# A change to a kernel

A Trainium2 kernel in raw Bass. Each change is traced through the code before it is run; then its result is given, and at the end why.

## The inputs

From the reference program:

~~~python
D_MODEL = 2048
BATCH = 1
SEQ = 128
DEPTH = 1
DEC_BATCH = 1
DEC_SEQ = 512
PAST_LEN = 128
GRID_W = 64
N_HEADS = 12
HEAD_DIM = 128
D_ATTN = N_HEADS * HEAD_DIM
D_SSM = 512
SSM_GROUP = 16
N_GROUPS = D_SSM // SSM_GROUP
STATE_DIM = 64
D_MIX = D_ATTN + D_SSM
D_IN = 3 * D_ATTN + D_SSM
WIN_H = 8
WIN_W = 16
Q_COL_BLOCK = 16
K_COL_BLOCK = 32
N_COL_BLOCKS = GRID_W // Q_COL_BLOCK
CTX_Q_BLOCK = 128
N_EXPERTS = 16
EXPERT_FF = 1024
CAPACITY_FACTOR = 2
EPS = 1e-6
NEG_INF = -1e30
kernel_name = "hymba_natten_s5_ec_diffusion_step"
~~~

The reference program's inputs, by name, type and shape:

~~~text
x_prompt: float32 [1, 128, 2048]
x_sample: float32 [1, 512, 2048]
cache_k: float32 [1, 1, 128, 12, 128]
cache_v: float32 [1, 1, 128, 12, 128]
state_ssm_re: float32 [1, 1, 2, 32, 64]
state_ssm_im: float32 [1, 1, 2, 32, 64]
c: float32 [1, 2048]
c_ctx: float32 [2048]
w_ada: float32 [1, 2048, 12288]
b_ada: float32 [1, 12288]
norm1_g: float32 [1, 2048]
norm2_g: float32 [1, 2048]
w_in: float32 [1, 2048, 5120]
q_norm_g: float32 [1, 128]
k_norm_g: float32 [1, 128]
rel_pos_bias: float32 [1, 12, 15, 31]
ssm_a_re: float32 [1, 2, 32, 64]
ssm_a_im: float32 [1, 2, 32, 64]
ssm_log_dt: float32 [1, 2, 32]
ssm_b_re: float32 [1, 2, 32, 64, 16]
ssm_b_im: float32 [1, 2, 32, 64, 16]
ssm_c_re: float32 [1, 2, 32, 16, 64]
ssm_c_im: float32 [1, 2, 32, 16, 64]
ssm_d: float32 [1, 512]
w_glu: float32 [1, 512, 512]
b_glu: float32 [1, 512]
w_out: float32 [1, 2048, 2048]
w_router: float32 [1, 2048, 16]
w_expert_gate: float32 [1, 16, 2048, 1024]
w_expert_up: float32 [1, 16, 2048, 1024]
w_expert_down: float32 [1, 16, 1024, 2048]
~~~

## The kernel

This version passes the check below. Parts that the changes do not touch are left out, as marked.

~~~python
from contextlib import ExitStack, contextmanager
import math
import numpy as np
import concourse.bass as bass
from concourse import mybir
F32 = mybir.dt.float32
U32 = mybir.dt.uint32
ALU = mybir.AluOpType
ACT = mybir.ActivationFunctionType
AX = mybir.AxisListType.X
P = 128
D = 2048
KT = D // P
N_CTX = 128
N_LAT = 512
TOK = N_CTX + N_LAT
TT = TOK // P
GRID_W = 64
ROWS = N_LAT // GRID_W
HEADS = 12
HD = 128
D_ATTN = HEADS * HD
D_SSM = 512
STATE = 64
SSM_C = 16
MIX_T = (D_ATTN + D_SSM) // P
CHUNKS_M = D_SSM // P
QS = 4
EXPERTS = 16
FF = 1024
CAP_L = 2 * N_LAT // EXPERTS
CAP_C = 2 * N_CTX // EXPERTS
SLOTS = CAP_L + CAP_C
EPS = 1e-6
NEG = -1e30
RPB_W = 31
RPB_H = 15
SPAN = 7 * RPB_W + 32 + 16
RPB_PAD = 16
SEG = 32
NSEG = N_LAT // SEG
BANK = 512
ADA_MIX = 2 * D // BANK
assert ADA_MIX // 2 == TT - 1, "a tile of x after every two pieces"
ADA_LATE = 4 * D // (8 * CHUNKS_M)
KEY_START = [0, 64, 192, 256]
VARIANT = [0, 1, 1, 2]
BIAS_OFF = [16, 8, 0]
START = 12
RING_SLOTS = 8
class Chain:
    def __init__(self, eng, sem):
        self.eng, self.sem, self.base, self.k = eng, sem, 0, 0
    def mark(self, ins):
        ins.then_inc(self.sem, 1)
        self.k += 1
    def wait(self):
        self.eng.wait_ge(self.sem, self.base + self.k)
    def link(self, ins):
        self.mark(ins)
        self.wait()
    @contextmanager
    def body(self, i, per):
        start, self.base, self.k = self.base + self.k, self.base + self.k + i * per, 0
        yield
        assert self.k == per, (self.k, per)
        self.base, self.k = start, 0
    def passed(self, n):
        self.base = self.base + n
def trunk_step(nc, t, out):
    ctx = ExitStack()
    with ctx:
        def sb(name, shape, dt=F32):
            return ctx.enter_context(nc.sbuf_tensor(name, shape, dt))
        free = []
        def sem(name):
            return ctx.enter_context(nc.semaphore(name))
        def free_sem(name, start=START):
            s = sem(name)
            free.append((s, start))
            return s
        def apart(eng):
            eng.sem_inc(s_steps, 1)
        mod_d = nc.dram_tensor("mod_rows", (2, 6 * D), F32, kind="Internal").ap()
        h2_d = nc.dram_tensor("h2_rows", (TOK, D), F32, kind="Internal").ap()
        PS = ctx.enter_context(nc.psum_tensor("PS", [P, 8 * BANK], F32))
        def bank(b, n=BANK, at=0):
            return PS[:, b * BANK + at:b * BANK + at + n]
        consts = sb("consts", [P, 352])
# ... lines 90 to 111 left out
        def at(start):
            used[0] = start
        def take(n, parts=P):
            a = used[0]
            used[0] += n
            assert used[0] <= 31880, used[0]
            return work[0:parts, a:a + n]
# ... lines 119 to 121 left out
        BT = take(2048).rearrange("p (m d c l) -> p m (d c l)", m=4, d=2, c=2)
        CT = take(3072).rearrange("p (m d c l) -> p m d c l", m=4, d=2, c=3)
# ... lines 124 to 208 left out
        RING = RING_SLOTS
        w_ring = [work[:, i * 4096:(i + 1) * 4096] for i in range(RING - 1)] + [hT_[:, 6144:6144 + 4096]]
        gate2 = mixT_[0:SLOTS, 0:D]
        xs = [mixT_[0:SLOTS, D * (1 + i):D * (2 + i)] for i in range(2)]
        y_e = [mixT_[0:SLOTS, D * (3 + i):D * (4 + i)] for i in range(2)]
        xsT = [hT_[:, i * 1280:(i + 1) * 1280].rearrange("p (k s) -> p k s", k=KT) for i in range(2)]
        act_g = hT_[:, 2560:2560 + 8 * SLOTS]
        actT = [hT_[:, 3200 + i * 640:3840 + i * 640].rearrange("p (k s) -> p k s", k=8) for i in range(2)]
        s_eps = sem("s_eps")
        s_xsum = sem("s_xsum")
# ... lines 219 to 323 left out
        s_gate2 = sem("s_gate2")
        s_w = [sem(f"s_w{i}") for i in range(RING)]
        s_row = sem("s_row")
        s_row_to = sem("s_row_to")
        s_gath = [sem(f"s_gath{i}") for i in range(2)]
        s_xsT = sem("s_xsT")
        s_xsev = sem("s_xsev")
        s_used = free_sem("s_used")
        s_sg = sem("s_sg")
        s_hh = free_sem("s_hh")
        s_ye = free_sem("s_ye")
        s_scat = sem("s_scat")
        s_added = free_sem("s_added")
        s_cload = sem("s_cload")
        s_xss = sem("s_xss")
        s_finm = free_sem("s_finm")
        s_fin = sem("s_fin")
        s_dve = sem("s_dve")
        s_pool = sem("s_pool")
        s_biased = sem("s_biased")
        s_rsum = sem("s_rsum")
        s_rstd = sem("s_rstd")
        s_h2m = sem("s_h2m")
        y_out, new_k, new_v, st_re, st_im = (out[n] for n in ("y", "new_k", "new_v", "st_re", "st_im"))
        w_in_v = t["w_in"].rearrange("(k p) n -> p k n", p=P)
        w_ada_v = t["w_ada"].rearrange("(k p) n -> p k n", p=P)
        w_out_v = t["w_out"].rearrange("(k p) n -> p k n", p=P)
        w_gate_v = t["w_gate"].rearrange("e (p k) n -> p e k n", p=P)
        w_up_v = t["w_up"].rearrange("e (p k) n -> p e k n", p=P)
        w_down_v = t["w_down"].rearrange("e (k p) n -> p e k n", p=P)
        def done_gate_up(e):
            return 8 if isinstance(e, int) and e == 0 else 12 * e + 4
        def windows(a):
            if a == 4:
                return [(64, TT - 1, 0, P)]
            first = KEY_START[a]
            if first % P == 0:
                local = [(64, first // P, 0, P), (64 + P, first // P + 1, 0, P)]
            else:
                return [(0, first // P, 64, P), (P, first // P + 1, 0, P), (64 + 256, None, 0, P),
                        (2 * P, first // P + 2, 0, 64)]
            return local + [(64 + 256, None, 0, P)]
        def more_heads(g):
            return not isinstance(g, int) or g < HEADS - 1
        def heads_in_turn(eng, step):
            step(0, 0, 0, None)
            with eng.Fori(0, HEADS // 2 - 1) as i:
                step(2 * i + 1, 1, i, 2 * i)
                step(2 * i + 2, 0, i + 1, 2 * i + 1)
            step(HEADS - 1, 1, HEADS // 2 - 1, HEADS - 2)
            step(None, 0, None, HEADS - 1)
        block = ctx.enter_context(nc.Block())
        @block.sync
        def _(sp):
            for s, n in free:
                sp.sem_inc(s, n)
            sp.dma_start(consts[:, :], t["consts"]).then_inc(s_const, 16)
            with sp.Fori(0, ADA_MIX // 2) as i:
                for s in range(2):
                    n = 2 * i + s
                    sp.wait_ge(s_ada_mm, START + n - 1)
                    apart(sp)
                    sp.wait_ge(s_mod, START + n - 1)
                    apart(sp)
                    sp.dma_start(w_ada_ring[s], w_ada_v[:, :, bass.ds(n * BANK, BANK)]).then_inc(s_ada[s], 16)
                    sp.dma_start(b_ada_ring[s], t["b_ada"][:, bass.ds(n * BANK, BANK)].to_broadcast([2, BANK]))\
                        .then_inc(s_ada[s], 16)
            for s in range(2):
# ... lines 392 to 397 left out
            sp.wait_ge(s_tab, 1)
            with sp.Fori(0, CHUNKS_M) as m:
                sp.wait_ge(s_u, START + m)
                apart(sp)
# ... lines 402 to 410 left out
            def head_weights(h, s):
                for j in range(3):
                    sp.dma_start(w_qkv[s][:, :, j, :], w_in_v[:, :, bass.ds(h * P + j * D_ATTN, P)])\
                        .then_inc(s_wqkv[s], 16)
            def head_cache(h, s):
                sp.dma_start(kc_in[s], t["cache_k"][:, bass.ds(h * P, P)]).then_inc(s_cache[s], 16)
                sp.dma_start(vc[s], t["cache_v"][:, bass.ds(h * P, P)]).then_inc(s_cache[s], 16)
# ... lines 418 to 427 left out
            head_cache(1, 1)
            with sp.Fori(1, HEADS // 2) as i:
                for s in range(2):
                    h = 2 * i + s
# ... lines 432 to 444 left out
            for n in range(4):
                s = n % 2
                if n >= 2:
                    sp.wait_ge(s_omm, START + 5 * (n - 1))
                sp.dma_start(w_out_ring[s], w_out_v[:, :, n * BANK:(n + 1) * BANK]).then_inc(s_wout[s], 16)
                if n == 0:
                    sp.dma_start(x1, t["x"].rearrange("(t p) d -> p t d", p=P)).then_inc(s_xre, 16)
                if n >= 2:
                    sp.wait_ge(s_x1, START + 5 * (n - 1))
                for c in range(2):
                    sp.dma_start(gate1[s][:, c, :], mod_d[1 - c:2 - c, 2 * D + n * BANK:2 * D + (n + 1) * BANK]
                                 .to_broadcast([P, BANK])).then_inc(s_g1[s], 16)
            sp.wait_ge(s_pv, START + 5 * HEADS)
            sp.wait_ge(s_o, START + 5 * HEADS)
            for s in range(2):
                sp.wait_ge(s_kvout[s], 32 + 32 * (HEADS // 2))
            for dst, part in ((scale2, 4), (shift2, 3)):
                for c in range(2):
                    sp.dma_start(dst[:, c, :], mod_d[1 - c:2 - c, part * D:(part + 1) * D].to_broadcast([P, D]))\
                        .then_inc(s_n2load, 16)
            sp.dma_start(norm2, t["norm2"].to_broadcast([P, D])).then_inc(s_n2load, 16)
            sp.dma_start(w_r, t["w_router"].rearrange("(k p) e -> p k e", p=P)).then_inc(s_n2load, 16)
            def piece(e, j, r):
                dst = w_ring[r % RING]
                if j < 8:
                    src = (w_gate_v, w_up_v)[j % 2][:, bass.ds(e, 1), 4 * (j // 2):4 * (j // 2) + 4, :]
                    dst = dst.rearrange("p (k n) -> p k n", k=4)
                else:
                    src = w_down_v[:, bass.ds(e, 1), 2 * (j - 8):2 * (j - 8) + 2, :]
                    dst = dst.rearrange("p (k n) -> p k n", k=2)
                sp.dma_start(dst, src.rearrange("p e k n -> p (e k) n")).then_inc(s_w[r % RING], 16)
            sp.wait_ge(s_omm, START + 5 * 4)
            for j in range(4):
                piece(0, j, j)
            sp.wait_ge(s_x1, START + 5 * 4)
            sp.wait_ge(s_h2, TT)
            piece(0, 4, 4)
            piece(0, 5, 5)
            sp.wait_ge(s_slot, 1)
            piece(0, 6, 6)
            sp.wait_ge(s_x1out, 16 * TT)
            piece(0, 7, 7)
            def next_piece(e, j, r, before):
                sp.wait_ge(s_used, START + before + r - RING + 1)
                apart(sp)
                piece(e, j, r)
            with sp.Fori(0, EXPERTS // 2 - 1) as i:
                for s in range(2):
                    for j in range(8):
                        next_piece(2 * i + 1 + s, j, 8 + 12 * s + j, 24 * i)
                    for j in range(8, 12):
                        next_piece(2 * i + s, j, 8 + 12 * s + j, 24 * i)
            last = 24 * (EXPERTS // 2 - 1)
            for j in range(8):
                next_piece(EXPERTS - 1, j, 8 + j, last)
            for j in range(8, 12):
                next_piece(EXPERTS - 2, j, 8 + j, last)
            for j in range(8, 12):
                next_piece(EXPERTS - 1, j, 12 + j, last)
            sp.wait_ge(s_scat, 16 * EXPERTS)
        @block.scalar
        def _(act):
            act.dma_start(x_in, t["x"][0:P, :]).then_inc(s_x, 16)
            act.dma_start(crow, t["c_rows"]).then_inc(s_small, 16)
            for name, r, n in (("b_glu", 0, 4), ("ssm_d", 4, 4), ("norm1", 8, 16), ("q_norm", 24, 1), ("k_norm", 25, 1)):
                act.dma_start(prow[r:r + n, :], t[name]).then_inc(s_small, 16)
            act.dma_start(ldt, t["log_dt"]).then_inc(s_rows, 16)
            for dst, name in ((r_are, "a_re"), (r_aim, "a_im"), (r_h0r, "h0_re"), (r_h0i, "h0_im")):
                act.dma_start(dst, t[name]).then_inc(s_rows, 16)
            act.wait_ge(s_bzero, 2)
            for c, name in enumerate(("b_re", "b_im")):
                v = bexp[:, c, :].rearrange("p (t g e) -> p t g e", t=32, g=2)
                for g in range(2):
                    src = t[name].rearrange("(r g) p c -> g p r c", g=2)[g]
                    act.dma_start(v[64 * g:64 * g + 64, :, g, :], src).then_inc(s_bload, 16)
            for c, name in enumerate(("c_re", "c_im")):
                v = cexp[:, c, :].rearrange("p (t l) -> p t l", t=8)
                for q in range(QS):
                    for g in range(2):
                        src = t[name].rearrange("(m q g) c p -> q g c m p", q=QS, g=2)[q, g]
                        row = 32 * q + 16 * g
                        act.dma_start(v[row:row + 16, :, 64 * g:64 * g + 64], src).then_inc(s_cload, 16)
            act.wait_ge(s_pt, 1)
            act.wait_ge(s_pcol, 1)
            act.activation(cT[:, :], bank(0, 32, 32), ACT.Silu).then_inc(s_ct, 1)
            act.wait_ge(s_rows, 80)
            act.activation(r_tmp[0][:, 0:2], ldt, ACT.Exp).then_inc(s_ract, 1)
# ... lines 532 to 536 left out
            def x_sums(i):
                act.wait_ge(s_x, 16 * (i + 1))
                act.wait_ge(s_xt, START + 4 * i)
                act.activation(x_n, x_in, ACT.Square, accum_out=small[:, 0:1]).then_inc(s_xsum, 1)
                act.wait_ge(s_xsum, i + 1)
                act.wait_ge(s_eps, 1)
                act.activation(small[:, 1:2], small[:, 0:1], ACT.Sqrt, bias=eps[:, :], scale=1 / D).then_inc(s_xss, 1)
            def x_turned(i):
                for b in range(4):
                    act.wait_ge(s_xt, START + 4 * i + b + 1)
                    act.activation(hT[:, 4 * b:4 * b + 4, bass.ds(i * P, P)], bank(4 + b).rearrange("p (k t) -> p k t", k=4),
                                   ACT.Copy).then_inc(s_xev, 1)
            x_sums(0)
            x_turned(0)
            with act.Fori(0, ADA_MIX // 2) as i:
                act.wait_ge(s_xn, START + i + 1)
                act.dma_start(x_in, t["x"][bass.ds(i * P + P, P), :]).then_inc(s_x, 16)
                x_sums(i + 1)
                for s in range(2):
                    act.wait_ge(s_mod, START + 2 * i + s + 1)
                    act.dma_start(mod_d[:, bass.ds((2 * i + s) * BANK, BANK)], mod_ring[s]).then_inc(s_modout[s], 16)
                x_turned(i + 1)
            for n in range(4):
# ... lines 560 to 576 left out
            def context_phases(m, j):
                act.wait_ge(s_table, 8 * m + j + 1)
                act.activation(rot[j % 3][:, :, N_LAT:TOK], rot[j % 3][:, :, 0:N_CTX], ACT.Copy).then_inc(s_rot, 1)
            act.wait_ge(s_tab, 1)
            with act.Fori(0, CHUNKS_M) as m:
                act.wait_ge(s_y, START + 8 * m)
                act.wait_ge(s_back, START + 8 * m)
# ... lines 584 to 588 left out
                for dst, src in ((E2m, E2), (E1m, E1)):
                    src = src.rearrange("p c (d m q) s -> p (c d) m (q s)", d=2, m=4)[:, :, bass.ds(m, 1), :]
                    one.append((dst.rearrange("p c d q s -> p (c d) (q s)"), src.rearrange("p a m n -> p a (m n)")))
                for n, which in enumerate((0, 5, 6)):
                    src = lanev[:, which, :].rearrange("p (d m q) -> p d m q", d=2, m=4)[:, :, bass.ds(m, 1), :]
                    one.append((lanem[:, n], src.rearrange("p d m q -> p d (m q)")))
# ... lines 595 to 627 left out
            def slot(g, gs, k):
                if g is None:
                    return
                if k < 5:
                    n, b = 5 * g + k, (gs + k) % 2
                    act.wait_ge(s_mx, START + n + 1)
                    act.wait_ge(s_pT, START + n - 1)
                    w = 3 * P if k < 4 else P
                    act.activation(probs[b][:, 64:64 + w], bank(6, w), ACT.Exp, bias=small[:, 2 + b:3 + b],
                                   accum_out=small[:, 4 + b:5 + b]).then_inc(s_ex, 1)
                if 1 <= k < 6:
# ... lines 639 to 642 left out
                    if w == 4 * P:
                        act.activation(probsT_half[64:P, 0:P], bank(7, P)[64:P, :], ACT.Copy)
                        act.activation(probsT_half[0:64, P:2 * P], bank(7, P, 3 * P)[0:64, :], ACT.Copy)
                        act.activation(probsT[:, 0:2 * P], bank(7, 2 * P, P), ACT.Copy).then_inc(s_pTev, 1)
                    else:
                        act.activation(probsT[:, 0:w], bank(7, w), ACT.Copy).then_inc(s_pTev, 1)
            def root(h, which):
                act.wait_ge(s_ss, START + 2 * h + which + 1)
                act.activation(rstd, bank(4, TOK), ACT.Sqrt, bias=eps[:, :], scale=1 / HD).then_inc(s_root, 1)
            def step(h, s, pair, g):
                gs = 1 - s
                if h is None:
                    for k in range(7):
                        slot(g, gs, k)
                    return
                slot(g, gs, 0)
                slot(g, gs, 1)
# ... lines 660 to 688 left out
            heads_in_turn(act, step)
            with act.Fori(0, 2) as i:
                for s in range(2):
                    n = 2 * i + s
                    for tt in range(TT):
                        act.wait_ge(s_x1, START + 5 * n + tt + 1)
                        act.wait_ge(s_ss2, START + 5 * n + tt)
                        act.activation(junk, x1[:, tt, bass.ds(n * BANK, BANK)], ACT.Square,
                                       accum_out=ssq[:, tt, bass.ds(n, 1)]).then_inc(s_ss2, 1)
            for tt in range(TT):
# ... lines 699 to 704 left out
                for b in range(4):
                    act.wait_ge(s_h2T, 4 * tt + b + 1)
                    if tt >= 2:
                        act.wait_ge(s_logit, tt - 1)
                    act.activation(h2T[tt % 2][:, 4 * b:4 * b + 4, :], bank(b).rearrange("p (k t) -> p k t", k=4), ACT.Copy)\
                        .then_inc(s_h2Tev, 1)
                act.wait_ge(s_nmx, tt + 1)
                act.activation(aff[:, tt, :], bank(4 + tt % 2, 16), ACT.Exp, bias=stat[:, tt, 2:3],
                               accum_out=stat[:, tt, 3:4]).then_inc(s_eaff, 1)
            act.wait_ge(s_h2out[0], 48)
            act.wait_ge(s_h2out[1], 32)
            act.wait_ge(s_logit, TT)
            act.dma_start(gate2[0:CAP_L, :], mod_d[1:2, 5 * D:6 * D].to_broadcast([CAP_L, D])).then_inc(s_gate2, 16)
            act.dma_start(gate2[CAP_L:SLOTS, :], mod_d[0:1, 5 * D:6 * D].to_broadcast([CAP_C, D])).then_inc(s_gate2, 16)
            def tokens_out(e, s):
                for b in range(4):
                    act.wait_ge(s_xsT, 4 * e + b + 1)
                    act.activation(xsT[s][:, 4 * b:4 * b + 4, :].rearrange("p k s -> p (k s)"),
                                   bank(7, 4 * SLOTS), ACT.Copy).then_inc(s_xsev, 1)
            def hidden(e):
                act.wait_ge(s_used, START + done_gate_up(e))
                act.wait_ge(s_hh, START + 2 * e)
                act.activation(act_g[:, 0:6 * SLOTS], bank(0, 6 * SLOTS), ACT.Silu).then_inc(s_sg, 1)
                act.activation(act_g[:, 6 * SLOTS:8 * SLOTS], bank(1, 2 * SLOTS), ACT.Silu).then_inc(s_sg, 1)
            act.wait_ge(s_x1out, 16 * TT)
            tokens_out(0, 0)
            hidden(0)
            tokens_out(1, 1)
            with act.Fori(0, EXPERTS // 2 - 1) as i:
                for s in range(2):
                    hidden(2 * i + 1 + s)
                    tokens_out(2 * i + 2 + s, s)
            hidden(EXPERTS - 1)
        @block.tensor
        def _(pe):
            def turn(dst, src, parts=P):
                return pe.transpose(dst, src, ident[0:parts, 0:parts])
            pe.wait_ge(s_const, 16)
            pe.wait_ge(s_small, 96)
            turn(bank(0, 26), prow, 26)
            turn(bank(0, 32, 32), crow, 32).then_inc(s_pt, 1)
            pe.wait_ge(s_rows, 80)
            pe.wait_ge(s_rdve, 3)
            for n, src in enumerate((r_tmp[2], r_tmp[7], r_tmp[6], r_tmp[10], r_tmp[11], r_h0r, r_h0i)):
                last = turn(bank(1, 32, 32 * n), src, 32)
            last.then_inc(s_lane, 1)
            def turn_x(i):
                pe.wait_ge(s_xn, START + i + 1)
                pe.wait_ge(s_xev, START + 4 * i)
                for b in range(4):
                    for k in range(4):
                        last = turn(bank(4 + b, P, k * P), x_n[:, (4 * b + k) * P:(4 * b + k + 1) * P])
                    last.then_inc(s_xt, 1)
            turn_x(0)
            pe.wait_ge(s_ct, 1)
            with pe.Fori(0, ADA_MIX // 2) as i:
                for s in range(2):
                    pe.wait_ge(s_ada[s], 32 * (i + 1))
                    pe.wait_ge(s_mod, START + 2 * i + s - 1)
                    for k in range(KT):
                        last = pe.matmul(bank(2 + s)[0:2, :], cTv[:, :, k], w_ada_ring[s][:, k, :],
                                         start=(k == 0), stop=(k == KT - 1))
# ... lines 767 to 786 left out
            def bu(m, j):
                q, d = j // 2, j % 2
                pe.wait_ge(s_rmul, START + 8 * m + j)
                rows = slice(32 * q, 32 * q + 32)
                for c in range(2):
                    for col, n in ((0, N_LAT), (N_LAT, N_CTX)):
                        last = pe.matmul(bank(2 * c, n, col), BTm[rows, d, c, :], uT[rows, d, col:col + n],
                                         start=True, stop=True)
                last.then_inc(s_bu, 1)
            def y(m, j):
                q, d = j // 2, j % 2
                pe.wait_ge(s_back, START + 8 * m + j + 1)
                pe.wait_ge(s_backp, START + 8 * m + j + 1)
                if j == 0:
                    pe.wait_ge(s_yu, START + m)
                for col, n in ((0, N_LAT), (N_LAT, N_CTX)):
                    for x, kind in enumerate((0, 1, 2, 2)):
                        last = pe.matmul(bank(4, n, col)[32 * q:32 * q + 32, :], CTm[:, d, kind, 32 * q:32 * q + 32],
                                         back[:, x, col:col + n], start=(d == 0 and x == 0), stop=(d == 1 and x == 3))
                last.then_inc(s_y, 1)
            def late_rows(m, j):
                pe.wait_ge(s_late[j % 2], 32 * (4 * m + j // 2 + 1))
                pe.wait_ge(s_late_row, START + 8 * m + j - 1)
                dst = bank(6 + j % 2, ADA_LATE)[0:2, :]
                for k in range(KT):
                    pe.matmul(dst, cTv[:, :, k], w_late[j % 2][:, k, :], start=(k == 0), stop=False)
                pe.matmul(dst, ones[0:1, 0:2], b_late[j % 2], start=False, stop=True).then_inc(s_late_mm, 1)
            with pe.Fori(0, CHUNKS_M) as m:
                pe.wait_ge(s_wu, 16 * (m + 1))
                pe.wait_ge(s_uev, START + 2 * m)
# ... lines 817 to 848 left out
            def slot(g, gs, k):
                if g is None:
                    return
                if k < 5:
                    n = 5 * g + k
# ... lines 854 to 859 left out
                    if k < 4:
                        pe.matmul(bank(6, 256), q, kT[gs][:, KEY_START[k]:KEY_START[k] + 256], start=True, stop=True)
                        pe.matmul(bank(6, P, 256), q, kcT[gs], start=True, stop=True).then_inc(s_sc, 1)
                    else:
                        pe.matmul(bank(6, P), q, kT[gs][:, N_LAT:TOK], start=True, stop=True).then_inc(s_sc, 1)
                if 1 <= k < 6:
                    n = 5 * g + k - 1
                    pe.wait_ge(s_pn, n + 1)
                    pe.wait_ge(s_pTev, START + n)
                    for x, (col, _, _, _) in enumerate(windows(k - 1)):
                        last = turn(bank(7, P, x * P), probs[(gs + k - 1) % 2][:, col:col + P])
                    last.then_inc(s_pT, 1)
                if 2 <= k:
                    a, n = k - 2, 5 * g + k - 2
                    pe.wait_ge(s_pTev, START + n + 1)
                    pe.wait_ge(s_o, START + n)
                    if a == 0 and more_heads(g):
                        pe.wait_ge(s_root, START + 2 * g + 3)
                    if a == 3 and more_heads(g):
                        pe.wait_ge(s_root, START + 2 * g + 4)
                    if a == 4 and more_heads(g):
                        pe.wait_ge(s_knev, START + g + 2)
                    dst = bank(5, P)
                    ws = windows(a)
                    for x, (_, tile, lo, hi) in enumerate(ws):
                        v = vc[gs] if tile is None else vS[gs][:, tile, :]
                        if len(ws) < 4:
                            p = probsT[:, x * P:(x + 1) * P]
                        else:
                            p = {0: probsT_half[:, 0:P], 1: probsT[:, 0:P], 2: probsT[:, P:2 * P],
                                 3: probsT_half[:, P:2 * P]}[x]
# ... lines 891 to 893 left out
            def values(h, s, tile):
                if tile == 0:
                    pe.wait_ge(s_qn, h + 1)
                for k in range(KT):
                    last = pe.matmul(bank(2 * s, P, tile * P), hT[:, k, tile * P:(tile + 1) * P], w_qkv[s][:, k, 2, :],
                                     start=(k == 0), stop=(k == KT - 1))
                if tile >= 3:
                    last.then_inc(s_vmm, 1)
            def step(h, s, pair, g):
                gs = 1 - s
                if h is None:
                    for k in range(7):
                        slot(g, gs, k)
                    return
                pe.wait_ge(s_wqkv[s], 48 * (pair + 1))
                pe.wait_ge(s_kn, START + h)
                def part(which, dst, col, n, ks):
                    for k in ks:
                        last = pe.matmul(bank(dst, n, col), w_qkv[s][:, k, which, :], hT[:, k, col:col + n],
                                         start=(k == 0), stop=(k == KT - 1))
                    return last
                part(0, 2 * s, 0, N_LAT, range(0, KT // 2))
                slot(g, gs, 0)
# ... lines 917 to 928 left out
                for col, n in ((0, N_LAT), (N_LAT, N_CTX)):
                    last = pe.matmul(bank(4, n, col), ones, sq[0][:, col:col + n], start=True, stop=True)
                last.then_inc(s_ss, 1)
                slot(g, gs, 2)
# ... lines 933 to 940 left out
                for col, n in ((0, N_LAT), (N_LAT, N_CTX)):
                    last = pe.matmul(bank(4, n, col), ones, sq[1][:, col:col + n], start=True, stop=True)
                last.then_inc(s_ss, 1)
                values(h, s, 2)
# ... lines 945 to 954 left out
            pe.wait_ge(s_o, START + 5 * HEADS)
            with pe.Fori(0, 2) as i:
                for s in range(2):
                    pe.wait_ge(s_wout[s], 16 * (i + 1))
# ... lines 959 to 969 left out
                    if tt:
                        pe.wait_ge(s_h2Tev, 4 * (tt - 1) + b + 1)
                    for k in range(4):
                        last = turn(bank(b, P, k * P), h2[tt % 2][:, (4 * b + k) * P:(4 * b + k + 1) * P])
                    last.then_inc(s_h2T, 1)
                if tt >= 2:
                    pe.wait_ge(s_aff, tt - 1)
                for b in range(4):
                    pe.wait_ge(s_h2Tev, 4 * tt + b + 1)
                    for k in range(4 * b, 4 * b + 4):
                        last = pe.matmul(bank(4 + tt % 2, 16), h2T[tt % 2][:, k, :], w_r[:, k, :], start=(k == 0),
                                         stop=(k == KT - 1))
                last.then_inc(s_logit, 1)
            for tt in range(TT):
                pe.wait_ge(s_aff, tt + 1)
                dst = bank(6, P, P * tt) if tt < 4 else bank(7, P)
                last = turn(dst[0:EXPERTS, :], aff[:, tt, :])
            last.then_inc(s_affT, 1)
            pe.wait_ge(s_top, 1)
            turn(bank(0, 16)[0:SLOTS, :], top_v, 16)
            turn(bank(0, 16, 16)[0:SLOTS, :], top_f, 16).then_inc(s_topT, 1)
            def turn_four(e, s, b):
                pe.wait_ge(s_xsev, 4 * e + b)
                for k in range(4 * b, 4 * b + 4):
                    last = turn(bank(7, SLOTS, (k - 4 * b) * SLOTS), xs[s][:, k::KT], SLOTS)
                last.then_inc(s_xsT, 1)
            def hidden_at(u, f):
                return bank(2 * u, SLOTS, f * SLOTS) if f < 6 else bank(1, SLOTS, (2 * u + f - 6) * SLOTS)
            def landed(r, rounds):
                pe.wait_ge(s_w[r % RING], 16 * (rounds + r // RING + 1))
            def gate_up(e, s, r0, rounds):
                pe.wait_ge(s_xsev, 4 * e + 4)
                pe.wait_ge(s_hh, START + 2 * e)
                for j in range(8):
                    landed(r0 + j, rounds)
                    u = j % 2
                    w = w_ring[(r0 + j) % RING].rearrange("p (k n) -> p k n", k=4)
                    for k in range(4 * (j // 2), 4 * (j // 2) + 4):
                        for f in range(8):
                            opens = k == 0 and (f == 0 or (f == 6 and u == 0))
                            for h in range(2):
                                last = pe.matmul(hidden_at(u, f)[64 * h:64 * h + 64, :],
                                                 w[:, k % 4, f * P + 64 * h:f * P + 64 * h + 64], xsT[s][:, k, :],
                                                 start=opens, stop=(k == KT - 1), skip_group_check=True)
                    last.then_inc(s_used, 1)
            def down(e, s, r0, rounds, tokens):
                pe.wait_ge(s_hh, START + 2 * e + 2)
                pe.wait_ge(s_ye, START + 4 * e)
                for j in range(4):
                    landed(r0 + j, rounds)
                    w = w_ring[(r0 + j) % RING].rearrange("p (k n) -> p k n", k=2)
                    for k in range(2):
                        for c in range(4):
                            last = pe.matmul(bank(3 + c)[0:SLOTS, :], actT[s][:, 2 * j + k, :],
                                             w[:, k, c * BANK:(c + 1) * BANK],
                                             start=(j == 0 and k == 0), stop=(j == 3 and k == 1))
                    last.then_inc(s_used, 1)
                    if tokens is not None:
                        if j == 0:
                            pe.wait_ge(s_gath[tokens[1]], tokens[2])
                        turn_four(tokens[0], tokens[1], j)
            for e in range(2):
                pe.wait_ge(s_gath[e], 16)
                for b in range(4):
                    turn_four(e, e, b)
                if e == 0:
                    gate_up(0, 0, 0, 0)
            with pe.Fori(0, EXPERTS // 2 - 1) as i:
                for s in range(2):
                    gate_up(2 * i + 1 + s, 1 - s, 8 + 12 * s, 3 * i)
                    down(2 * i + s, s, 16 + 12 * s, 3 * i, (2 * i + 2 + s, s, 16 * (i + 2)))
            last_round = 3 * (EXPERTS // 2 - 1)
            gate_up(EXPERTS - 1, 1, 8, last_round)
            down(EXPERTS - 2, 0, 16, last_round, None)
            down(EXPERTS - 1, 1, 20, last_round, None)
        @block.vector
        def _(dve):
            ch = Chain(dve, s_dve)
            TT_, TS_, STT = dve.tensor_tensor, dve.tensor_scalar, dve.scalar_tensor_tensor
            dve.wait_ge(s_pt, 1)
            dve.tensor_copy(pcol[:, :], bank(0, 26)).then_inc(s_pcol, 1)
            dve.wait_ge(s_pcol, 1)
            ch.link(TS_(q_gain[:, :], q_gain_raw, HD ** -0.5, None, ALU.mult))
            dve.memset(eps[:, :], EPS).then_inc(s_eps, 1)
            dve.wait_ge(s_rows, 80)
            dve.wait_ge(s_ract, 1)
            r = r_tmp
            for half in range(2):
                cols = slice(64 * half, 64 * half + 64)
                dt = r[0][:, half:half + 1]
                ch.mark(TS_(r[3][:, cols], r_aim[:, cols], dt, None, ALU.mult))
                last = TS_(r[1][:, cols], r_are[:, cols], dt, None, ALU.mult)
                if half == 0:
                    ch.mark(last)
            last.then_inc(s_rdve, 1)
            ch.wait()
            MAGIC = 1.5 * 2.0 ** 23
            C1 = 6.28125
            C2 = float(np.float32(np.floor((2 * math.pi - C1) * 2 ** 21) / 2 ** 21))
            C3 = 2 * math.pi - C1 - C2
            ch.link(TS_(r[5], r[3], 1 / (2 * math.pi), MAGIC, ALU.mult, ALU.add))
            ch.link(TS_(r[5], r[5], MAGIC, None, ALU.subtract))
            ch.link(STT(r[4], r[5], -C1, r[3], ALU.mult, ALU.add))
            ch.link(STT(r[4], r[5], -C2, r[4], ALU.mult, ALU.add))
            ch.link(STT(r[4], r[5], -C3, r[4], ALU.mult, ALU.add))
# ... lines 1075 to 1082 left out
            ch.link(TT_(r[13], r_aim, r_aim, ALU.mult))
            ch.mark(TS_(r[8], r[8], 1.0, None, ALU.subtract))
            ch.link(TT_(r[12], r[12], r[13], ALU.add))
            ch.mark(dve.reciprocal(r[12], r[12]))
# ... lines 1087 to 1096 left out
            def x_norm(i):
                dve.wait_ge(s_xss, i + 1)
                ch.link(dve.reciprocal(small[:, 9:10], small[:, 1:2]))
                TS_(x_n, x_in, small[:, 9:10], None, ALU.mult).then_inc(s_xn, 1)
            x_norm(0)
            with dve.Fori(0, ADA_MIX // 2) as i, ch.body(i, 1):
                x_norm(i + 1)
                for s in range(2):
# ... lines 1105 to 1121 left out
            def rotate_in(m, j):
                dve.wait_ge(s_rot, 8 * m + j + 1)
                dve.wait_ge(s_bu, 8 * m + j + 1)
                R = rot[j % 3]
                for x, (src, ph) in enumerate(((0, 0), (2, 1), (2, 0), (0, 1))):
                    last = TT_(prod[j % 2][:, x], bank(src, TOK), R[:, ph], ALU.mult)
                last.then_inc(s_rmul, 1)
# ... lines 1129 to 1142 left out
            def rotate_back(m, j):
# ... lines 1144 to 1147 left out
                dve.wait_ge(s_y, START + n)
                for x, (c, ph) in enumerate(((0, 0), (1, 1))):
                    for sl in ((slice(0, TOK),) if d == 0 else (slice(0, N_LAT), slice(N_LAT, TOK))):
                        dst = back[:, x, sl] if d == 0 else back[:, x, sl][:, ::-1]
                        last = TT_(dst, gsc[:, c, sl], rot[j % 3][:, ph, sl], ALU.mult)
                last.then_inc(s_back, 1)
                dve.wait_ge(s_back, START + n + 1)
                dve.wait_ge(s_backp, START + n + 1)
                at_ = TOK - 1 if d == 0 else N_LAT
                ch.mark(TT_(finm[:, 0, d, q:q + 1], back[:, 0, at_:at_ + 1], back[:, 1, at_:at_ + 1], ALU.subtract))
                TT_(finm[:, 1, d, q:q + 1], back[:, 2, at_:at_ + 1], back[:, 3, at_:at_ + 1], ALU.add).then_inc(s_finm, 1)
            with dve.Fori(0, CHUNKS_M) as m, ch.body(m, 18):
                dve.wait_ge(s_smcopy, 7 * (m + 1))
                dve.wait_ge(s_uev, START + 2 * (m + 1))
# ... lines 1162 to 1191 left out
            def slot(g, gs, k):
                if g is None:
                    return
                if k < 5:
# ... lines 1196 to 1198 left out
                    if k < 4:
                        dve.wait_ge(s_biasm, START + g + 1)
                        TT_(bank(6, 256), bank(6, 256), biasm[gs][:, VARIANT[k], :], ALU.add).then_inc(s_biased, 1)
                        dve.wait_ge(s_biased, 4 * g + k + 1)
                    dve.tensor_reduce(small[:, 2 + b:3 + b], bank(6, w), AX, ALU.max, negate=True).then_inc(s_mx, 1)
                if k >= 2:
                    a, n = k - 2, 5 * g + k - 2
# ... lines 1206 to 1214 left out
            def normed(h, s, which, dst, src, gain, done):
                dve.wait_ge(s_root, START + 2 * h + which + 1)
                dve.reciprocal(rstd, rstd).then_inc(s_rstd, 1)
                dve.wait_ge(s_rstd, 2 * h + which + 1)
                STT(dst, bank(src, TOK), gain, rstd, ALU.mult, ALU.mult).then_inc(done, 1)
# ... lines 1220 to 1250 left out
            def norm(tt):
                c = 0 if tt < 4 else 1
                dve.wait_ge(s_nroot, tt + 1)
                ch.link(dve.reciprocal(stat[:, tt, 1:2], stat[:, tt, 5:6]))
                if tt >= 2:
                    dve.wait_ge(s_h2out[tt % 2], 16 * (tt // 2))
                    dve.wait_ge(s_h2T, 4 * (tt - 1))
                STT(h2[tt % 2], x1[:, tt, :], stat[:, tt, 1:2], scale2[:, c, :], ALU.mult, ALU.mult).then_inc(s_h2m, 1)
            def route(tt):
                dve.wait_ge(s_logit, tt + 1)
                dve.tensor_reduce(stat[:, tt, 2:3], bank(4 + tt % 2, 16), AX, ALU.max, negate=True).then_inc(s_nmx, 1)
                dve.wait_ge(s_eaff, tt + 1)
                ch.link(dve.reciprocal(stat[:, tt, 4:5], stat[:, tt, 3:4]))
                TS_(aff[:, tt, :], aff[:, tt, :], stat[:, tt, 4:5], None, ALU.mult).then_inc(s_aff, 1)
            for tt in range(TT + 1):
                if tt < TT:
# ... lines 1267 to 1287 left out
            ch.mark(dve.tensor_copy(slot_gate, bank(0, 16)[0:SLOTS, :]))
            dve.tensor_copy(slot_row, bank(0, 16, 16)[0:SLOTS, :]).then_inc(s_slot, 1)
            ch.wait()
            dve.wait_ge(s_gate2, 32)
            def hidden(e, s):
                dve.wait_ge(s_used, START + done_gate_up(e))
                dst = actT[s].rearrange("p k s -> p (k s)")
                dve.wait_ge(s_sg, 2 * e + 1)
                TT_(dst[:, 0:6 * SLOTS], bank(2, 6 * SLOTS), act_g[:, 0:6 * SLOTS], ALU.mult).then_inc(s_hh, 1)
                dve.wait_ge(s_sg, 2 * e + 2)
                TT_(dst[:, 6 * SLOTS:8 * SLOTS], bank(1, 2 * SLOTS, 2 * SLOTS), act_g[:, 6 * SLOTS:8 * SLOTS], ALU.mult)\
                    .then_inc(s_hh, 1)
            def result(e, s):
                dve.wait_ge(s_added, START + e)
                dve.wait_ge(s_used, START + 12 * e + (20 if not isinstance(e, int) or e < EXPERTS - 1 else 12))
                for j in range(4):
                    cols = slice(j * BANK, (j + 1) * BANK)
                    STT(y_e[s][:, cols], bank(3 + j)[0:SLOTS, :], slot_gate[:, bass.ds(e, 1)], gate2[:, cols],
                        ALU.mult, ALU.mult).then_inc(s_ye, 1)
            hidden(0, 0)
            with dve.Fori(0, EXPERTS // 2 - 1) as i:
# ... lines 1309 to 1315 left out
        def _(pool):
            ch = Chain(pool, s_pool)
            TT_ = pool.tensor_tensor
            pool.memset(mixT_[:, 4096:4096 + 2048], 0.0).then_inc(s_bzero, 1)
            pool.memset(cexp.rearrange("p c n -> p (c n)"), 0.0).then_inc(s_bzero, 1)
            def complex_product(re, im, a, b, scratch):
                t0, t1 = scratch
                ch.mark(TT_(t0, a[0], b[0], ALU.mult))
                ch.link(TT_(t1, a[1], b[1], ALU.mult))
                ch.link(TT_(re, t0, t1, ALU.subtract))
                ch.mark(TT_(t0, a[0], b[1], ALU.mult))
                ch.link(TT_(t1, a[1], b[0], ALU.mult))
                ch.link(TT_(im, t0, t1, ALU.add))
            pool.wait_ge(s_bload, 64)
            pool.wait_ge(s_pcol, 2)
            def spread(x):
                return x.rearrange("p (t n) -> p t n", t=32)
# ... lines 1333 to 1357 left out
            def table(m, j):
# ... lines 1359 to 1364 left out
                R = rot[j % 3]
                e1 = [E1m[:, c, d, q, :].unsqueeze(2).to_broadcast([P, NSEG, SEG]) for c in range(2)]
                e2 = [E2m[:, c, d, q, :].unsqueeze(1).to_broadcast([P, NSEG, SEG]) for c in range(2)]
                def grid(x):
                    return x[:, 0:N_LAT].rearrange("p (a s) -> p a s", a=NSEG)
# ... lines 1370 to 1379 left out
            def add_parts(m, j):
                n = 8 * m + j
                pool.wait_ge(s_rmul, START + n + 1)
                apart(pool)
                pool.wait_ge(s_scan, START + n)
                apart(pool)
                pr = prod[j % 2]
                ch.mark(TT_(rin[:, 0], pr[:, 0], pr[:, 1], ALU.add))
                TT_(rin[:, 1], pr[:, 2], pr[:, 3], ALU.subtract).then_inc(s_radd, 1)
# ... lines 1389 to 1436 left out
            for tt in range(TT):
                pool.wait_ge(s_h2m, tt + 1)
                apart(pool)
                TT_(h2[tt % 2], h2[tt % 2], shift2[:, 0 if tt < 4 else 1, :], ALU.add).then_inc(s_h2, 1)
            def rows_of(e):
                return slot_row[:, e:e + 1] if isinstance(e, int) else slot_row[:, bass.ds(e, 1)]
            def gather(e, s):
                if not isinstance(e, int) or e > 1:
                    pool.wait_ge(s_xsT, 4 * e - 4)
                    apart(pool)
                pool.tensor_copy(row_from[s], rows_of(e)).then_inc(s_row, 1)
                pool.wait_ge(s_row, e + 1)
                apart(pool)
                pool.indirect_dma_start(xs[s], None, h2_d, bass.IndirectOffsetOnAxis(ap=row_from[s], axis=0))\
                    .then_inc(s_gath[s], 16)
            def scatter(e, s):
                if not isinstance(e, int) or e > 0:
                    pool.wait_ge(s_scat, 16 * e)
                    apart(pool)
                pool.sem_inc(s_added, 1)
                pool.tensor_copy(row_to[s], rows_of(e)).then_inc(s_row_to, 1)
                pool.wait_ge(s_row_to, e + 1)
                apart(pool)
                pool.wait_ge(s_ye, START + 4 * e + 4)
                apart(pool)
                pool.indirect_dma_start(y_out, bass.IndirectOffsetOnAxis(ap=row_to[s], axis=0), y_e[s], None,
                                        compute_op=ALU.add).then_inc(s_scat, 16)
# ... lines 1464 to 1475 left out
            scatter(EXPERTS - 1, 1)
            pool.wait_ge(s_scat, 16 * EXPERTS)
def kernel(**inputs):
    import numpy as _np
# ... lines 1480 to 1508 left out
    t = {n: nc.dram_tensor(f"in_{n}", v.shape, _mybir.dt.from_np(v.dtype), kind="ExternalInput").ap()
         for n, v in arrays.items()}
    shapes = {"y": (TOK, D), "new_k": (P, D_ATTN), "new_v": (P, D_ATTN), "st_re": (32, P), "st_im": (32, P)}
    out = {n: nc.dram_tensor(f"out_{n}", s, F32, kind="ExternalOutput").ap() for n, s in shapes.items()}
# ... lines 1513 to 1520 left out
~~~

## The check

Each version is built for the chip and then run in the instruction-level simulator with its race detector on. The run must end, and the outputs must be finite and agree with the reference within bounds. A version can fail by a data race, a semaphore race, a deadlock, NaN or inf, wrong values, a read of memory that it has not written, or a refusal by the build. The simulator fills memory that was never written with NaN and refuses most reads of bytes that still belong to an earlier tile.

## Change 1, to the kernel above

~~~diff
--- before.py
+++ after.py
@@ -351,8 +351,12 @@
         w_gate_v = t["w_gate"].rearrange("e (p k) n -> p e k n", p=P)
         w_up_v = t["w_up"].rearrange("e (p k) n -> p e k n", p=P)
         w_down_v = t["w_down"].rearrange("e (k p) n -> p e k n", p=P)
+        ORDER = [0, 8, 1, 2, 9, 3, 4, 10, 5, 6, 11, 7]
+        USED = [0, 2, 1, 3, 5, 4, 6, 8, 7, 9, 11, 10]
+        def used_up_to(r):
+            return r + 1 if r < 8 else r - (r - 8) % 12 + USED[(r - 8) % 12] + 1
         def done_gate_up(e):
-            return 8 if isinstance(e, int) and e == 0 else 12 * e + 4
+            return 8 if isinstance(e, int) and e == 0 else 12 * e + 7
         def windows(a):
             if a == 4:
                 return [(64, TT - 1, 0, P)]
@@ -485,20 +489,16 @@
             sp.wait_ge(s_x1out, 16 * TT)
             piece(0, 7, 7)
             def next_piece(e, j, r, before):
-                sp.wait_ge(s_used, START + before + r - RING + 1)
+                sp.wait_ge(s_used, START + before + used_up_to(r - RING))
                 apart(sp)
                 piece(e, j, r)
+            for q, j in enumerate(ORDER):
+                next_piece(1 if j < 8 else 0, j, 8 + q, 0)
             with sp.Fori(0, EXPERTS // 2 - 1) as i:
                 for s in range(2):
-                    for j in range(8):
-                        next_piece(2 * i + 1 + s, j, 8 + 12 * s + j, 24 * i)
-                    for j in range(8, 12):
-                        next_piece(2 * i + s, j, 8 + 12 * s + j, 24 * i)
+                    for q, j in enumerate(ORDER):
+                        next_piece(2 * i + 2 + s - j // 8, j, 20 + 12 * s + q, 24 * i)
             last = 24 * (EXPERTS // 2 - 1)
-            for j in range(8):
-                next_piece(EXPERTS - 1, j, 8 + j, last)
-            for j in range(8, 12):
-                next_piece(EXPERTS - 2, j, 8 + j, last)
             for j in range(8, 12):
                 next_piece(EXPERTS - 1, j, 12 + j, last)
             sp.wait_ge(s_scat, 16 * EXPERTS)
@@ -732,8 +732,8 @@
             tokens_out(1, 1)
             with act.Fori(0, EXPERTS // 2 - 1) as i:
                 for s in range(2):
+                    tokens_out(2 * i + 2 + s, s)
                     hidden(2 * i + 1 + s)
-                    tokens_out(2 * i + 2 + s, s)
             hidden(EXPERTS - 1)
         @block.tensor
         def _(pe):
@@ -997,51 +997,58 @@
                 return bank(2 * u, SLOTS, f * SLOTS) if f < 6 else bank(1, SLOTS, (2 * u + f - 6) * SLOTS)
             def landed(r, rounds):
                 pe.wait_ge(s_w[r % RING], 16 * (rounds + r // RING + 1))
-            def gate_up(e, s, r0, rounds):
+            def gate_up(s, j, r, rounds):
+                landed(r, rounds)
+                u = j % 2
+                w = w_ring[r % RING].rearrange("p (k n) -> p k n", k=4)
+                for k in range(4 * (j // 2), 4 * (j // 2) + 4):
+                    for f in range(8):
+                        opens = k == 0 and (f == 0 or (f == 6 and u == 0))
+                        for h in range(2):
+                            last = pe.matmul(hidden_at(u, f)[64 * h:64 * h + 64, :],
+                                             w[:, k % 4, f * P + 64 * h:f * P + 64 * h + 64], xsT[s][:, k, :],
+                                             start=opens, stop=(k == KT - 1), skip_group_check=True)
+                last.then_inc(s_used, 1)
+            def down(e, s, k, r, rounds):
+                if k % 2 == 0:
+                    landed(r, rounds)
+                w = w_ring[r % RING].rearrange("p (k n) -> p k n", k=2)
+                for c in range(4):
+                    if k == 0:
+                        pe.wait_ge(s_ye, START + 4 * (e - 1) + c + 1)
+                    last = pe.matmul(bank(3 + c)[0:SLOTS, :], actT[s][:, k, :], w[:, k % 2, c * BANK:(c + 1) * BANK],
+                                     start=(k == 0), stop=(k == 7))
+                if k % 2 == 1:
+                    last.then_inc(s_used, 1)
+            def expert(e, s, r0, rounds, tokens):
                 pe.wait_ge(s_xsev, 4 * e + 4)
                 pe.wait_ge(s_hh, START + 2 * e)
                 for j in range(8):
-                    landed(r0 + j, rounds)
-                    u = j % 2
-                    w = w_ring[(r0 + j) % RING].rearrange("p (k n) -> p k n", k=4)
-                    for k in range(4 * (j // 2), 4 * (j // 2) + 4):
-                        for f in range(8):
-                            opens = k == 0 and (f == 0 or (f == 6 and u == 0))
-                            for h in range(2):
-                                last = pe.matmul(hidden_at(u, f)[64 * h:64 * h + 64, :],
-                                                 w[:, k % 4, f * P + 64 * h:f * P + 64 * h + 64], xsT[s][:, k, :],
-                                                 start=opens, stop=(k == KT - 1), skip_group_check=True)
-                    last.then_inc(s_used, 1)
-            def down(e, s, r0, rounds, tokens):
-                pe.wait_ge(s_hh, START + 2 * e + 2)
-                pe.wait_ge(s_ye, START + 4 * e)
-                for j in range(4):
-                    landed(r0 + j, rounds)
-                    w = w_ring[(r0 + j) % RING].rearrange("p (k n) -> p k n", k=2)
-                    for k in range(2):
-                        for c in range(4):
-                            last = pe.matmul(bank(3 + c)[0:SLOTS, :], actT[s][:, 2 * j + k, :],
-                                             w[:, k, c * BANK:(c + 1) * BANK],
-                                             start=(j == 0 and k == 0), stop=(j == 3 and k == 1))
-                    last.then_inc(s_used, 1)
-                    if tokens is not None:
-                        if j == 0:
-                            pe.wait_ge(s_gath[tokens[1]], tokens[2])
-                        turn_four(tokens[0], tokens[1], j)
+                    gate_up(s, j, r0 + ORDER.index(j), rounds)
+                    down(e - 1, 1 - s, j, r0 + ORDER.index(8 + j // 2), rounds)
+                    if tokens is not None and j % 2 == 1:
+                        if j == 1:
+                            pe.wait_ge(s_gath[1 - s], tokens)
+                        turn_four(e + 1, 1 - s, j // 2)
             for e in range(2):
                 pe.wait_ge(s_gath[e], 16)
                 for b in range(4):
                     turn_four(e, e, b)
                 if e == 0:
-                    gate_up(0, 0, 0, 0)
-            with pe.Fori(0, EXPERTS // 2 - 1) as i:
-                for s in range(2):
-                    gate_up(2 * i + 1 + s, 1 - s, 8 + 12 * s, 3 * i)
-                    down(2 * i + s, s, 16 + 12 * s, 3 * i, (2 * i + 2 + s, s, 16 * (i + 2)))
-            last_round = 3 * (EXPERTS // 2 - 1)
-            gate_up(EXPERTS - 1, 1, 8, last_round)
-            down(EXPERTS - 2, 0, 16, last_round, None)
-            down(EXPERTS - 1, 1, 20, last_round, None)
+                    for j in range(8):
+                        if j == 0:
+                            pe.wait_ge(s_xsev, 4)
+                        gate_up(0, j, j, 0)
+            expert(1, 1, 8, 0, 32)
+            with pe.Fori(0, EXPERTS // 2 - 2) as i:
+                expert(2 * i + 2, 0, 20, 3 * i, 16 * (i + 2))
+                expert(2 * i + 3, 1, 32, 3 * i, 16 * (i + 3))
+            rounds = 3 * (EXPERTS // 2 - 2)
+            expert(EXPERTS - 2, 0, 20, rounds, 16 * (EXPERTS // 2))
+            expert(EXPERTS - 1, 1, 32, rounds, None)
+            pe.wait_ge(s_hh, START + 2 * EXPERTS)
+            for k in range(8):
+                down(EXPERTS - 1, 1, k, 44 + k // 2, rounds)
         @block.vector
         def _(dve):
             ch = Chain(dve, s_dve)
~~~

### Trace

1. The hunks in order.
   - Setup: adds `ORDER`, `USED` and `used_up_to`; `done_gate_up(e)` goes from 12e+4 to 12e+7. Touches waits on `s_used`.
   - Sync: a prologue for r 8..19, a loop r=20+12s+q, and a tail of four pieces. Touches `w_ring`, `s_w`, `s_used`.
   - Scalar: `tokens_out` moves before `hidden` in the loop. Touches bank 7, `xsT`, banks 0 and 1, `act_g`.
   - Tensor: `gate_up` per piece, `down` per k, new `expert`. Touches banks 0-7 and waits on `s_ye`, `s_hh`, `s_xsev`, `s_gath`, `s_w`.

2. Does `USED` match the order of PE increments? In `expert`, j=0 gives gate 0 (increment) and down k=0 (none). j=1 gives gate 1, then down k=1, which increments for piece 8. The increment order is 0,1,8,2,3,9,4,5,10,6,7,11. Positions taken in load order 0,8,1,2,9,3,4,10,5,6,11,7 are 0,2,1,3,5,4,6,8,7,9,11,10. That is `USED` entry for entry.

3. Slot reuse. Round r needs round r-8 consumed.
   - Prologue q=0..7: waits START+1..8, expert 0's pieces.
   - q=8..11: `used_up_to(8..11)` = 9, 11, 10, 12.
   - First loop trip, r=20: `used_up_to(12)` = 12-4+5+1 = 14. Round 12 is piece 9 of the first block, position 5, count 8+6=14.
   - Middle trip i=3, s=1, q=0: r=32, before=72; `used_up_to(24)` = 24-4+6+1 = 27, absolute 99. Absolute round 96 is block start 92, q=4, count 92+6=98 by hand, which disagrees.

4. Correction to step 3. (24-8)%12 is 4, so `USED[4]`=5 and the value is 24-4+5+1=26, absolute 98. It agrees.
   - Tail: before=168, r=20..23, counts 14, 13, 15, 17. Block e=15 starts at 176, so 168+14=182=176+6 for q=4; q=5..7 give 181, 183, 185, also right.

5. Can SP wait for a use that needs a piece behind it in its own queue? Round 17 waits for count 11, which needs pieces 0, 8, 1 of block 1, rounds 8, 9, 10, already issued. A use looks at most one load position ahead, while reuse lies eight back. No cycle closes here.

6. Which expert is loaded? `2 * i + 2 + s - j // 8`: j<8 subtracts 0, j=8..11 subtracts 1. Trips give gates 2..15 and downs 1..14; the prologue gives gate 1 and down 0; the tail gives down 15. PE: `expert(1, 1, 8, 0, 32)`, loop r0=20 and 32 with rounds 3i for i=0..5 (experts 2..13), then rounds=18: expert 14 at 20+144=164 and 15 at 176. Last downs use 44+144=188..191. `landed(44, 18)` waits 16*(18+5+1)=384 on slot 4, the 24th load of that slot.

7. Do two DMAs in flight share one `s_w`? The Trainium skill's DMA page warns that early engine completions of a later DMA can fill a count. Here round r+8 is issued only after round r's `s_used`, whose matmuls followed `landed(r)`. Down reads the odd k without a new wait, but k-1 waited for the same piece on the same engine.

8. `done_gate_up(e)`: gate 7 has position 10 in block e, so 8+12(e-1)+11 = 12e+7. For e=1 this is 19, for e=15 187. The tensor engine page states that matmuls complete in program order, so this count covers all of banks 0-2. Result's constant: block e+1 ends at 8+12(e+1)=12e+20; for 15, 188+4=192=12*15+12. Both hold.

9. PSUM banks. After gate 7, PE runs down k=7 (banks 3-6) and a turn (bank 7) while ACT and DVE read banks 0-2. The next `expert` opens with `pe.wait_ge(s_hh, START + 2 * e)`, covering both halves of hidden e-1. Could interleaved groups clear each other's bits? Gate opens banks 0, 1, 2; down starts once each in banks 3-6 at k=0; turns use bank 7. The PSUM page puts the zero region at one bank by written quadrants, so the open groups do not meet. Bank 1 is still opened only by u=0, f=6, before u=1 arrives.

10. The new `s_ye` wait: down of expert d waits START+4(d-1)+c+1 before bank 3+c. `result(d-1)` increments after bank 3+c as its number 4(d-1)+c+1. For d=0 the values are 9..12, met by the initial 12. DVE may read bank 4 while PE writes bank 3: different banks, which does not collide. For the final down d=15, c=3: START+60, the last increment of result 14.

11. SBUF operands. `expert(e, s)` has s=e%2: gates read `xsT[s]`, down reads `actT[1-s]` for e-1, turns read `xs[1-s]` for e+1. ACT writes `xsT[1-s]` after `s_xsT`, an increment by PE following gate e-1, the previous reader. Hidden e writes `actT[s]` only after count 12e+7, when down e-2 is long finished. `act_g` remains guarded by `s_hh`.

12. Gather counts: expert 1 turns tokens 2 from slot 0, second gather, 32. i=0: tokens 3 at slot 1, 32; tokens 4 at slot 0, 48. Expert 14: tokens 15, eighth gather of slot 1, 128=16*8. Pool's reuse wait `4 * e - 4` covers turns of e-2.

13. Does the ACT order deadlock? Old order would have: hidden(1) needs count 19, while PE's first turn of tokens 2 precedes gate 2 and the second turn needs `s_xsev` 9. New order: tokens_out(2) takes four turns, the last after down k=7, then hidden(1). PE's expert 2 wants `s_xsev` 12 and `s_hh` START+4, both then reachable. Final `hidden(15)` follows tokens 15 and hidden 14.

14. DVE and Pool loop bodies are left out and unchanged. DVE: hidden(e) is reached at 12e+7 and result(e-1) at 12e+8, and PE needs neither before its block ends; either order progresses. PE's early wait for gather e+1 (j=1) may sit behind scatter(e-2), which needs result(e-2), which needs block e-1 finished and `s_added` from scatter(e-3). None needs PE's current block. A Pool order with the scatter of e-1 before that gather would already have blocked the earlier PE code, whose down(e-1) waited for the same gather.

15. First expert: `pe.wait_ge(s_xsev, 4)` stays; the dropped `s_hh` wait was met by START alone, ordering nothing with DVE. Expert 0 increments eight times. Turns of tokens 1 wait 4..7, served after ACT's hidden(0), which needs count 8, already queued ahead.

16. Weighing: no failing count was found. The riskiest new access is down k=0 writing banks 3-6 while DVE still drains them; `pe.wait_ge(s_ye, START + 4 * (e - 1) + c + 1)` closes it bank by bank. Next is ring reuse, closed by `used_up_to`. The remaining doubt lies in the unseen DVE and Pool loops. The forecast is a pass.

Verdict before the run: it passes the check (chance of passing: 91 in 100).

### Result

The version passed the check. It also gave the right result on a Trainium2 chip.

## Why change 1 passed

A near version deadlocked:

~~~text
DeadlockException: Deadlock detected!
simulate(): machine quiescent with 40 timeline(s) still parked — deadlock:
  core 0 I-467: parked on SemWait { wait: SyncWait { sync_type: semaphore, id: 232, ant_name: Some("s_used"), wait_mode: sem_ge_reg, wait_value: None, wait_reg: Some("SP_tmp_464") }, receive_overhead_ns: 0 }
  core 0 I-4723: parked on SemWait { wait: SyncWait { sync_type: semaphore, id: 231, ant_name: Some("s_xsev"), wait_mode: sem_ge_imm, wait_value: Some(9), wait_reg: None }, receive_overhead_ns: 29 }
[cut]
~~~

From that version to this one:

~~~diff
--- before.py
+++ after.py
@@ -733,6 +733,6 @@
             with act.Fori(0, EXPERTS // 2 - 1) as i:
                 for s in range(2):
+                    tokens_out(2 * i + 2 + s, s)
                     hidden(2 * i + 1 + s)
-                    tokens_out(2 * i + 2 + s, s)
             hidden(EXPERTS - 1)
         @block.tensor
~~~

The most breakable place is the order of the two calls in the scalar engine's loop. In `expert`, PE interleaves the turns of tokens e+1 with the gate pieces of expert e. For e=1, the turn at j=1 waits `s_xsev` 8, already reached. The turn at j=3 waits 9, which only the first copy of `tokens_out(2, 0)` gives. At that point PE has made 8+6=14 increments of `s_used`. `hidden(1)` waits for START+19, since `done_gate_up` is now `12 * e + 7`.

With `hidden` first, the scalar engine waits for gate pieces that PE issues only after the copy queued behind `hidden`. The near version's message shows this: I-4723 is parked on `s_xsev` with `wait_value: Some(9)`. I-467 is parked on `s_used` in a register named `SP_tmp_464`, likely `next_piece` waiting for a slot that the stopped PE cannot free.

`tokens_out(2 * i + 2 + s, s)` placed before `hidden(2 * i + 1 + s)` breaks the cycle. Its first three copies raise `s_xsev` to 9, 10 and 11, which the turns at j=3, j=5 and j=7 wait for. The count reaches START+19 with gate piece 7, just before the turn at j=7, which the fourth copy then serves. The deciding rule comes from the code: each engine meets its waits in program order, so no wait on a late PE count may stand before a copy that PE needs to reach that count. The message confirms it.

The trace in hindsight. The forecast was right. Step 13 decided it: it named the old order's cycle through `s_xsev` 9 and the wait for count 19. Step 3 is false where it says "24-4+6+1 = 27, absolute 99": `USED[4]` is 5, so the value is 26, absolute 98, as step 4 corrected. Step 14 rested partly on the left-out DVE and Pool loop bodies; the passing run settles in the simulator that these do not block, and the chip run gave the right result.

To carry over. When PE work of two stages is interleaved in a raw Bass kernel, list for each consumer engine the waits in its program order, and check that no wait on a late PE count stands before a copy that PE needs to reach that count.
